# A change to a kernel

A Trainium2 kernel in raw Bass. Each change is traced through the code before it is run; then its result is given, and at the end why.

## The inputs

From the reference program:

~~~python
D_MODEL = 1024
BATCH = 1
SEQ = 128
DEPTH = 2
DEC_BATCH = 1
DEC_SEQ = 256
PAST_LEN = 128
GRID_W = 64
N_MIXERS = 2
N_DIFF = (DEPTH + 1) // 2
N_MLA = DEPTH // 2
N_MOD = 9
D_FF = 2816
DIFF_HEADS = 8
DIFF_HD = 64
DIFF_VD = 2 * DIFF_HD
MLA_HEADS = 16
MLA_NOPE = 64
MLA_ROPE = 32
MLA_QK = MLA_NOPE + MLA_ROPE
MLA_VD = 64
Q_RANK = 768
KV_RANK = 256
ROPE_THETA = 10000.0
EPS = 1e-6
Q_BLOCK = 128
DIFF_SCALE = DIFF_HD ** -0.5
MLA_SCALE = MLA_QK ** -0.5
kernel_name = "diffmla_macaron_adaln_prefix_step"
~~~

The reference program's inputs, by name, type and shape:

~~~text
x_prompt: float32 [1, 128, 1024]
x_sample: float32 [1, 256, 1024]
c: float32 [1, 1024]
cache_diff_k: float32 [1, 1, 128, 8, 2, 64]
cache_diff_v: float32 [1, 1, 128, 8, 128]
cache_mla_ckv: float32 [1, 1, 128, 256]
cache_mla_kpe: float32 [1, 1, 128, 32]
c_ctx: float32 [1024]
w_mod: float32 [2, 1024, 9216]
b_mod: float32 [2, 9216]
norm_g: float32 [2, 3, 1024]
ffn_w_in: float32 [2, 2, 1024, 5632]
ffn_w_out: float32 [2, 2, 2816, 1024]
diff_w_qkv: float32 [1, 1024, 3072]
diff_q_norm: float32 [1, 64]
diff_k_norm: float32 [1, 64]
diff_lambda: float32 [1, 4, 64]
diff_subln: float32 [1, 128]
diff_w_o: float32 [1, 1024, 1024]
mla_w_down: float32 [1, 1024, 1056]
mla_q_a_norm: float32 [1, 768]
mla_kv_a_norm: float32 [1, 256]
mla_w_q_up: float32 [1, 768, 1536]
mla_w_kv_up: float32 [1, 256, 2048]
mla_q_norm: float32 [1, 96]
mla_k_norm: float32 [1, 96]
mla_w_o: float32 [1, 1024, 1024]
~~~

## The kernel

This version passes the check below. Parts that the changes do not touch are left out, as marked.

~~~python
import math
from contextlib import ExitStack
import concourse.bass as bass
from concourse import mybir
import numpy as np
F32 = mybir.dt.float32
F32R = mybir.dt.float32r
ALU = mybir.AluOpType
ACT = mybir.ActivationFunctionType
AX = mybir.AxisListType
D = 1024
FF = 2816
P = 128
KD = D // P
KF = FF // P
T = 384
# ... lines 17 to 20 left out
NB = T // P
EPS = 1e-6
DEPTH = 2
DIFF_HEADS, DIFF_HD, DIFF_VD = 8, 64, 128
MLA_HEADS, NOPE, ROPE, MLA_VD = 16, 64, 32, 64
QK = NOPE + ROPE
Q_RANK, KV_RANK = 768, 256
# ... lines 28 to 30 left out
ROW = 512
# ... lines 32 to 54 left out
        for ph, count in (("in", KF), ("out", 2 * KD)):
# ... lines 56 to 69 left out
def build_step(nc, d, o):
    ctx = ExitStack()
    with ctx:
        def sem(name):
            return ctx.enter_context(nc.semaphore(name))
        def sb(name, shape, dt=F32, where=ctx):
            return where.enter_context(nc.sbuf_tensor(name, shape, dt))
# ... lines 77 to 81 left out
            kvk_hi = sb("kvk_hi", [P, 4, ROW], F32R, part)
        hx_hi = sb("hx_hi", [P, KD, TX], F32R)
# ... lines 84 to 88 left out
                kvk_raw = sb("kvk_raw", [P, 4, ROW], where=part2)
            kvk_lo = sb("kvk_lo", [P, 4, ROW], F32R, part)
# ... lines 91 to 96 left out
        hf = sb("hf", [P, 4, T])
# ... lines 98 to 113 left out
        epsc = sb("epsc", [P, 1])
# ... lines 115 to 123 left out
        ropes = sb("ropes", [P, 2, 2, 64 + ROPE])
        gq = sb("gq", [P, 2, DIFF_HD])
        gm = sb("gm", [P, 2, QK])
# ... lines 127 to 147 left out
            kck = sb("kck", [P, 2, P], where=part)
            kck_hi = sb("kck_hi", [P, 2, P], F32R, part)
# ... lines 150 to 188 left out
            kpg = sb("kpg", [P, 4, ROPE], where=part)
            kps = sb("kps", [P, 4, ROPE], where=part)
            kpss = sb("kpss", [P, 4], where=part)
            kraw = sb("kraw", [P, 2, ROW], where=part)
            kss0 = sb("kss0", [P, 16], where=part)
            krms0 = sb("krms0", [P, 16], where=part)
            kr0 = sb("kr0", [P, 16], where=part)
# ... lines 196 to 203 left out
                mq = sb("mq", [P, 2, NB, T], where=part2)
# ... lines 205 to 213 left out
        ksq0 = mkT[:, 10:12, :]
        k_spill = nc.dram_tensor("k_spill", [P, 2, ROW], F32, kind="Internal").ap()
        k_stage = wm[:, 3, :].rearrange("p (h c) -> p h c", h=2)
        def mkn(half, slot):
            if half == 0:
                return mk0[:, slot]
            return mk1a[:, slot] if slot < 3 else mk1b[:]
# ... lines 221 to 276 left out
        h_ctx = sem("h_ctx")
        h_ctx_act = sem("h_ctx_act")
        h_hi_done = sem("h_hi_done")
# ... lines 280 to 324 left out
        mproj_free = sem("mproj_free")
# ... lines 326 to 334 left out
        msq_done = sem("msq_done")
        mred_done = sem("mred_done")
        mrms_done = sem("mrms_done")
        mheads = sem("mheads")
# ... lines 339 to 343 left out
        vck_lo_done = sem("vck_lo_done")
        kvv_in = sem("kvv_in")
# ... lines 346 to 363 stand in the diff
        ms_ready = sem("ms_ready")
        mnm_ready = sem("mnm_ready")
# ... lines 366 to 386 left out
        PLAIN = {1: 0, 4: 1}
# ... lines 388 to 395 left out
        CTX_COUNT = {}
# ... lines 397 to 400 left out
        def context_done(n, k):
            on_act, count = CTX_COUNT[n, k]
# ... lines 403 to 484 left out
        def _(sp):
            def load(n, name, i, at):
                slot, width = n % SLOTS, PHASE[name, i][2]
                if n >= SLOTS:
                    sp.wait_ge(panel_used, n - SLOTS + 1)
                sp.dma_start(w_raw[:, slot, 0:width], src_of(name, i)[at]).then_inc(w_loaded[slot], 16)
            def load_mod(q):
                j = q - FIRST_MODS
                if j >= WM_SLOTS:
                    sp.wait_ge(mod_step, 2 * (j - WM_SLOTS + 1))
                sp.dma_start(wm[:, j % WM_SLOTS, :], d["w_mod"][j]).then_inc(wm_loaded[j % WM_SLOTS], 16)
            sp.dma_start(cond_raw, d["condT"]).then_inc(condT_in, 16)
            sp.dma_start(x[:, 0:KD // 2, :], d["xT"][:, 0:KD // 2, :]).then_inc(x_half_in, 16)
            sp.dma_start(x[:, KD // 2:KD, :], d["xT"][:, KD // 2:KD, :]).then_inc(x_in, 16)
            for k in range(KD):
                sp.dma_start(wm_first[:, k], d["w_mod_first"][k]).then_inc(wmf_loaded[k], 16)
                if k == 0:
                    load(0, "in", 0, 0)
                elif k == 2:
                    load(1, "in", 0, 1)
            load(2, "in", 0, 2)
            sp.dma_start(cond[:], d["cond"]).then_inc(cond_in, 16)
            sp.wait_ge(ss_ready, 1)
            asked = FIRST_MODS
            for name, i, count, width in _ORDER:
                base = PHASE[name, i][0]
                if (name, i) == ("in", 1):
                    sp.wait_ge(out_done, 16)
                for m in range(count):
# ... lines 514 to 523 stand in the diff
                        sp.dma_start(vck[:], d["cache_ckv"]).then_inc(vck_in, 16)
                    while asked < MODS and (MOD_AT[asked] <= n + 3 or asked < FIRST_MODS + WM_SLOTS) and (
                            asked < FIRST_MODS + WM_SLOTS or MOD_AT[asked - WM_SLOTS] <= n - SLOTS - 1) and (
# ... lines 527 to 530 left out
            for k in range(0, KD - 2, 2):
                sp.wait_ge(x_done, RES_BASE["out", 3] + k + 2)
                sp.dma_start(o["yT"][k:k + 2].rearrange("k p t -> p k t"), x[:, k:k + 2, :]).then_inc(y_done, 16)
            sp.wait_ge(x_done, RES_BASE["out", 3] + KD - 1)
            sp.dma_start(o["yT"][KD - 2], x[:, KD - 2, :]).then_inc(y_done, 16)
            sp.wait_ge(x_last, 1)
            sp.dma_start(o["yT"][KD - 1][:, LAT], x[:, KD - 1, LAT]).then_inc(y_done, 16)
            sp.wait_ge(x_done, RES_BASE["out", 3] + KD)
            sp.dma_start(o["yT"][KD - 1][:, CTX], x[:, KD - 1, CTX]).then_inc(y_done, 16)
            sp.wait_ge(y_done, 16 * (KD // 2 + 2))
        @block.gpsimd
        def _(pool):
# ... lines 543 to 551 left out
            for h in range(DIFF_HEADS):
# ... lines 553 to 555 left out
                pool.wait_ge(orin_ready, h + 1)
                if h >= 2:
                    pool.wait_ge(oT_ready, h - 1)
# ... lines 559 to 564 stand in the diff
                name, i, width = PANEL[n]
                slot = n % SLOTS
                act.wait_ge(w_loaded[slot], 16 * (n // SLOTS + 1))
                if n >= SLOTS:
                    act.wait_ge(panel_used, n - SLOTS + 1)
                nc.scalar.activation(w_hi[:, slot, 0:width], w_raw[:, slot, 0:width], ACT.Copy).then_inc(w_hi_done, 1)
            def high_of(name, i, k):
                high(PHASE[name, i][0] + k)
            def high_half(n, half):
# ... lines 574 to 578 left out
                nc.scalar.activation(w_hi[:, slot, cols], w_raw[:, slot, cols], ACT.Copy).then_inc(
                    w_hi_done if half else half_hi, 1)
            def root(n):
                act.wait_ge(ss_ready, n + 1)
                ss = ps[:, 4:4 + NB, T] if n in PLAIN else ps[:, 6, T:T + NB]
                nc.scalar.activation(std[:], ss, ACT.Sqrt, bias=epsc[:, 0:1],
                                     scale=1.0 / D).then_inc(std_ready, 1)
            def latents(n, k, gm, shift):
# ... lines 587 to 589 left out
                nc.scalar.activation(temp(n, k)[:, LAT], temp(n, k)[:, LAT], ACT.Identity, bias=shift,
                                     scale=gm).then_inc(h_lat, 1)
            def contexts(n, k, gm, shift):
                act.wait_ge(h_tmp, lat_val(n, k))
                nc.scalar.activation(temp(n, k)[:, CTX], temp(n, k)[:, CTX], ACT.Identity, bias=shift,
                                     scale=gm).then_inc(h_ctx_act, 1)
            def h_high(n, k):
                act.wait_ge(h_lat, lat_val(n, k))
                act.wait_ge(*context_done(n, k))
                nc.scalar.activation(h_hi[:, k, :], temp(n, k), ACT.Copy).then_inc(h_hi_done, 1)
            def cached_keys(half):
                act.wait_ge(mod_step, mods_before("in", 1, 0))
                act.wait_ge(cached_k, half + 1)
                nc.scalar.activation(k_stage[:, half, :], ps[:, CACHED_BANK[half], :], ACT.Copy).then_inc(k_staged, 1)
            def cached_values(half):
                act.wait_ge(mod_step, 2 * (MODS - FIRST_MODS))
                act.wait_ge(cached_v, half + 1)
                nc.scalar.activation(mv_all[:, 0, half * ROW:(half + 1) * ROW], ps[:, CACHED_BANK[half], :],
                                     ACT.Copy).then_inc(mv_done, 1)
            def norm(n, layer, part):
# ... lines 610 to 612 left out
                for b in range(NB):
                    blk = slice(b * P, (b + 1) * P)
                    c = 1 if b < 2 else 0
                    act.wait_ge(blk_tmp, NB * i + b + 1)
                    nc.scalar.activation(h_hi[:, 0, blk], temp(n, 0)[:, blk], ACT.Identity,
                                         bias=modc[:, shift, c:c + 1], scale=gmul[:, 0, c:c + 1]).then_inc(blk_hi, 1)
                for k in range(1, KD):
# ... lines 620 to 639 stand in the diff
                nc.scalar.activation(condT[:, :, 0:2], cond_raw, ACT.Silu).then_inc(condT_ready, 1)
                for k in range(KD):
                    if k == 0:
                        act.wait_ge(x_half_in, 16)
                    elif k == KD // 2:
                        act.wait_ge(x_in, 16)
                    nc.scalar.activation(squares_all[:, k, :], x[:, k, :], ACT.Square).then_inc(x_squared, 1)
                def copied(k):
# ... lines 648 to 650 left out
                    nc.scalar.activation(rowm[:, k % 2, :], ps[:, rows_bank(k), 0:2 * P],
                                         ACT.Copy).then_inc(rows_copied, 1)
# ... lines 653 to 661 left out
                nc.scalar.activation(sqacc[:], ps[:, 6, 0:T], ACT.Copy).then_inc(rb_ready, 1)
# ... lines 663 to 678 left out
            def xg_high(n, k):
                act.wait_ge(shift_ready, 2 * DEFER[n] + 1)
                for s, seg in SEGS:
                    ins = nc.scalar.activation(xg_of(n)[0][:, k, seg], x[:, k, seg], ACT.Copy, scale=gmul[:, k, s:s + 1])
                ins.then_inc(xg_hi_done, 1)
            def late_norm(f, n, layer, part):
# ... lines 685 to 690 left out
                nc.scalar.activation(sqacc[:], ps[:, 6, 0:T], ACT.Copy).then_inc(rb_ready, 1)
# ... lines 692 to 703 left out
                for m in range(2):
                    act.wait_ge(scaled_out, 2 * DEFER[n] + m + 1)
                    for s, seg in SEGS:
                        ins = nc.scalar.activation(sg[:, m, seg], sg[:, m, seg], ACT.Silu, bias=wshift[:, m, s:s + 1])
                    ins.then_inc(silu_done, 1)
                for m in range(2):
                    act.wait_ge(prod_ready, KF * f + m + 1)
                    nc.scalar.activation(g_hi[:, m, :], prod[:, m, :], ACT.Copy).then_inc(g_hi_done, 1)
            def squares(rb, k):
# ... lines 713 to 715 left out
                nc.scalar.activation(square[:] if k else sqacc[:], x[:, k, :], ACT.Square).then_inc(x_squared, 1)
            def ffn_in(f, start=0):
                base = PHASE["in", f][0]
                for m in range(start, KF):
# ... lines 720 to 724 left out
                    nc.scalar.activation(g_hi[:, m, :], prod[:, m % 2, :], ACT.Copy).then_inc(g_hi_done, 1)
            def ffn_out(f, late=None):
                base = PHASE["out", f][0]
                if f < 3:
                    nc.scalar.activation(var[:], var[:], ACT.Sqrt)
# ... lines 730 to 738 stand in the diff
                    if j == 2 * KD - 1 and f in (0, 2):
                        high_half(base + j + 2, 0)
                    if j % 2 and f < 3:
# ... lines 742 to 746 left out
                elif f < 3:
                    high_half(base + 2 * KD + 1, 1)
            def wo(l, late):
                base = PHASE["wo", l][0]
                nc.scalar.activation(var[:], var[:], ACT.Sqrt)
# ... lines 752 to 761 left out
            def diff():
                U = 2 * DIFF_HEADS
                base = PHASE["qkv", 0][0]
                def exps(u):
                    act.wait_ge(nm_ready, u + 1)
                    for j, (qb, at, slots) in enumerate(pieces(u)):
                        cols = slice(at, at + len(slots) * P)
                        for c in range(2):
                            n = 2 * j + c
                            nc.scalar.activation(e[:, u % 3, c, cols], ps[:, 2 * (u % 2) + c, cols], ACT.Exp,
                                                 bias=nm[:, u % 3, n:n + 1],
# ... lines 773 to 779 left out
                def head_roots(c):
                    act.wait_ge(red_done, c + 1)
                    nc.scalar.activation(rms[:, 0:24], ssq[:, 0:24], ACT.Sqrt, bias=epsc[:, 0:1],
                                         scale=1.0 / DIFF_HD).then_inc(rms_done, 1)
# ... lines 784 to 801 left out
                def out_head(h):
                    act.wait_ge(oT_ready, h + 1)
                    nc.scalar.activation(wo_from(0, h)[0], ps[:, 6, 0:T], ACT.Copy,
                                         scale=subg[:, 0:1]).then_inc(oT_hi, 1)
# ... lines 806 to 868 left out
            def mla():
                def rounded(j):
                    act.wait_ge(cT_ready, j + 1)
                    act.wait_ge(panel_used, PHASE["down", 0][0] + (5 if j < 4 else 6))
                    if j >= 6:
                        nc.scalar.activation(ckvo[:, j - 6, :], ps[:, C_BANK[j], CTX], ACT.Copy,
                                             scale=gdown[:, j:j + 1]).then_inc(ckv_out, 1)
                    nc.scalar.activation(h_hi[:, j, :], ps[:, C_BANK[j], 0:T], ACT.Copy,
                                         scale=gdown[:, j:j + 1]).then_inc(cT_hi, 1)
                def q_squares(c):
# ... lines 879 to 882 left out
                    nc.scalar.activation(msq3[:, :, 0:T], ps[:, b0:b0 + 3, 0:T], ACT.Square).then_inc(msq_done, 1)
                def q_roots(c):
# ... lines 885 to 887 left out
                    for b in range(NB):
                        ins = nc.scalar.activation(rms[:, 4 * b:4 * b + 4], ssq[:, 4 * b:4 * b + 4], ACT.Sqrt,
                                                   bias=qeps[:, b:b + 1], scale=1.0 / QK)
                    ins.then_inc(mrms_done, 1)
                def key_squares(half):
# ... lines 893 to 898 left out
                    nc.scalar.activation(msq3, ps[:, b0:b0 + 3, :], ACT.Square).then_inc(msq_done, 1)
                def key_roots(half):
                    act.wait_ge(mred_done, 5 + half)
                    nc.scalar.activation(rms[:, 0:24], ssq[:, 0:24], ACT.Sqrt, bias=epsc[:, 0:1],
                                         scale=1.0 / QK).then_inc(mrms_done, 1)
                def values(half, slot):
# ... lines 905 to 908 left out
                    nc.scalar.activation(mv_all[:, slot, half * ROW:(half + 1) * ROW], ps[:, V_BANKS[half][slot], :],
                                         ACT.Copy).then_inc(mv_done, 1)
                def evac(t):
                    act.wait_ge(mtr_ready, TURN_COUNT[t])
                    src = ps[0:QK, TURN_BANK[t], :].rearrange("p (h t) -> p h t", h=4)
                    if t < 12:
                        nc.scalar.activation(mdst(t), src, ACT.Copy).then_inc(mtr_act, 1)
                    else:
                        act.wait_ge(kgain_ready, 1)
                        nc.scalar.activation(mdst(t), src, ACT.Copy, scale=kgain[:, 0:1]).then_inc(mtr_act, 1)
                down = PHASE["down", 0][0]
                high_of("down", 0, 3)
                high_of("down", 0, 4)
                act.wait_ge(panel_used, down + 3)
# ... lines 923 to 929 stand in the diff
                for j in range(4):
                    rounded(j)
                high(qpanel(1, 0))
                act.wait_ge(panel_used, down + 6)
                nc.scalar.activation(cn[:, 2, 2 * DOWN:D], ps[:, 2, 0:D - 2 * DOWN], ACT.Copy).then_inc(cn_done, 1)
                nc.scalar.activation(cn[:, 0:2, 2 * DOWN:D], ps[:, 6:8, 0:D - 2 * DOWN], ACT.Copy).then_inc(cn_done, 1)
# ... lines 936 to 941 left out
                nc.scalar.activation(kvstd[:], dss[:, :, 2], ACT.Sqrt, bias=epsc[:, 0:1],
                                     scale=1.0 / KV_RANK).then_inc(kvstd_ready, 1)
# ... lines 944 to 959 left out
                evac(0)
                evac(1)
# ... lines 962 to 969 stand in the diff
                evac(4)
                evac(5)
# ... lines 972 to 993 left out
                def exps(u):
# ... lines 995 to 997 left out
                    for j, (qb, at, slots) in enumerate(mla_pieces(u)):
                        cols = slice(at, at + len(slots) * P)
                        nc.scalar.activation(me[:, u % 4, cols], ps[:, u % 4, cols], ACT.Exp,
                                             bias=nm[:, u % 4, j:j + 1],
                                             accum_out=rs[:, u % 4, j:j + 1]).then_inc(mexp_done, 1)
                def evac_aT(u):
# ... lines 1004 to 1007 left out
                    nc.scalar.activation(maT[:, u % 4, 0:n], ps[:, 4 + u % 2, 0:n], ACT.Copy).then_inc(mat_done, 1)
# ... lines 1009 to 1055 left out
        def _(v):
# ... lines 1057 to 1115 left out
            def reciprocal(n):
                v.wait_ge(std_ready, n)
                nc.vector.reciprocal(rstd[:], std[:]).then_inc(root_ready, 1)
# ... lines 1119 to 1243 left out
            def late_norm(f, n, layer, part):
# ... lines 1245 to 1260 left out
                for m in range(2):
                    v.wait_ge(silu_done, KF * f + m + 1)
                    for s, seg in SEGS:
                        ins = nc.vector.scalar_tensor_tensor(prod[:, m, seg], prod[:, m, seg],
# ... lines 1265 to 1271 left out
            def add_square(rb, k):
# ... lines 1273 to 1275 left out
                nc.vector.tensor_tensor(sqacc[:], sqacc[:], square[:], ALU.add).then_inc(sq_added, 1)
            def update(k, bank, final=False):
                for s, seg in reversed(SEGS):
                    ins = nc.vector.scalar_tensor_tensor(x[:, k, seg], ps[:, bank, seg], gres[:, k, s:s + 1],
                                                         x[:, k, seg], ALU.mult, ALU.add)
                    if final and s:
                        ins.then_inc(x_last, 1)
                ins.then_inc(x_done, 1)
            def ffn_in(f, start=0):
                base = PHASE["in", f][0]
                for m in range(start, KF):
# ... lines 1287 to 1298 left out
                    nc.vector.tensor_tensor(g_lo[:, m, :], prod[:, m % 2, :], g_hi[:, m, :].bitcast(F32),
                                            ALU.subtract).then_inc(g_ready, 1)
            def ffn_out(f, layer, part, after, late=None):
                base, rb = PHASE["out", f][0], RES_BASE["out", f]
                for j in range(2 * KD):
# ... lines 1304 to 1310 left out
                            shift_columns(late, *after)
                    if j % 2 == 0 and after:
                        if k > 1:
# ... lines 1314 to 1328 stand in the diff
                        v.wait_ge(vck_hi_done, 1)
                        nc.vector.tensor_tensor(vck_lo[:], vck[:], vck_hi[:].bitcast(F32),
                                                ALU.subtract).then_inc(vck_lo_done, 1)
                        v.wait_ge(kvv_hi_done, 1)
                        nc.vector.tensor_tensor(kvv_lo[:], kvv_raw[:], kvv_hi[:].bitcast(F32),
                                                ALU.subtract).then_inc(kvv_lo_done, 1)
# ... lines 1335 to 1339 left out
                if late:
                    add_square(rb, KD - 1)
                    xg_low(late, KD - 1)
                    reciprocal(late)
                    low(base + 2 * KD + 1)
                elif after:
# ... lines 1346 to 1383 left out
            count = [0]
            def step(ins):
                count[0] += 1
                ins.then_inc(dve, 1)
                v.wait_ge(dve, count[0])
            def rope(X, groups, half, off, blk):
                r = 4 * half
                cos = ropes[:, 0, blk, off:off + r].unsqueeze(1).to_broadcast([P, groups, r])
                sin = ropes[:, 1, blk, off:off + r].rearrange("p (c h f) -> p c h f", c=2, h=2)
                a1 = t1[:, 0:groups, 0:r]
                b1 = t2[:, 0:groups, 0:r]
                X4 = X.rearrange("p g (c h f) -> p g c h f", c=2, h=2)
                B4 = b1.rearrange("p g (c h f) -> p g c h f", c=2, h=2)
                nc.vector.tensor_tensor(a1, X, cos, ALU.mult)
                for h in range(2):
                    sh = sin[:, :, h, :].unsqueeze(1).to_broadcast([P, groups, 2, half])
# ... lines 1400 to 1515 left out
            def rope_heads(t4):
                cos = ropes[:, 0, :, 64:64 + ROPE].unsqueeze(2).to_broadcast([P, 2, 4, ROPE])
                X = t4[:, 0:2, :, NOPE:QK]
                hf_flat = hf[:].rearrange("p a t -> p (a t)")
                a1, b1 = (hf_flat[:, at:at + 8 * ROPE].rearrange("p (b g e) -> p b g e", b=2, g=4) for at in (0, 2 * T))
                nc.vector.tensor_tensor(a1, X, cos, ALU.mult)
                for b in range(2):
                    X4 = t4[:, b, :, NOPE:QK].rearrange("p g (c h f) -> p g c h f", c=2, h=2)
                    B4 = b1[:, b].rearrange("p g (c h f) -> p g c h f", c=2, h=2)
                    sin = ropes[:, 1, b, 64:64 + ROPE].rearrange("p (c h f) -> p c h f", c=2, h=2)
                    for h in range(2):
                        sh = sin[:, :, h, :].unsqueeze(1).to_broadcast([P, 4, 2, 8])
                        ins = nc.vector.tensor_tensor(B4[:, :, :, h, :], X4[:, :, :, 1 - h, :], sh, ALU.mult)
                step(ins)
                return nc.vector.tensor_tensor(X, a1, b1, ALU.add)
            def mla():
# ... lines 1532 to 1541 left out
                def q_sums(c):
                    v.wait_ge(msq_done, c + 1)
                    nc.vector.tensor_reduce(ssq[:, 0:12].rearrange("p (b g) -> p b g", b=NB),
                                            msq3[:, :, 0:T].rearrange("p b (g e) -> p b g e", g=4), AX.X,
                                            ALU.add).then_inc(mred_done, 1)
                def q_scaled(c):
# ... lines 1548 to 1553 left out
                    nc.vector.tensor_tensor(mq[:, c % 2].rearrange("p b (g e) -> p b g e", g=4),
                                            ps[:, b0:b0 + 3, 0:T].rearrange("p b (g e) -> p b g e", g=4),
                                            r4.unsqueeze(3).to_broadcast([P, NB, 4, QK]),
                                            ALU.mult).then_inc(mproj_free, 1)
                def q_heads(c):
                    t4 = mq[:, c % 2].rearrange("p b (g e) -> p b g e", g=4)
                    g4 = gm[:, 0, NOPE:QK].unsqueeze(1).unsqueeze(1).to_broadcast([P, NB, 4, ROPE])
                    v.wait_ge(mproj_free, c + 1)
                    step(nc.vector.tensor_tensor(t4[:, :, :, NOPE:QK], t4[:, :, :, NOPE:QK], g4, ALU.mult))
                    rope_heads(t4).then_inc(mheads, 1)
                def key_sums(half):
                    v.wait_ge(msq_done, 5 + half)
                    s3 = ssq[:, 0:24].rearrange("p (b g) -> p b g", b=3)
                    step(nc.vector.tensor_reduce(s3, msq3.rearrange("p b (g e) -> p b g e", g=8), AX.X, ALU.add))
                    nc.vector.tensor_tensor(s3, s3, kpss[:, 1:4].unsqueeze(2).to_broadcast([P, 3, 8]),
                                            ALU.add).then_inc(mred_done, 1)
                def key_inverse(half):
                    v.wait_ge(mrms_done, 5 + half)
                    step(nc.vector.reciprocal(rinv[:, 0:24], rms[:, 0:24]))
                r3 = rinv[:, 0:24].rearrange("p (b g) -> p b g", b=3)
                def key_nope(half, slot):
                    nc.vector.tensor_tensor(mkn(half, slot)[:, :, 0:NOPE],
                                            ps[:, K_BANKS[half][slot], :].rearrange("p (g e) -> p g e", g=8),
                                            r3[:, slot - 1, :].unsqueeze(2).to_broadcast([P, 8, NOPE]),
                                            ALU.mult).then_inc(kbank_free, 1)
                def key_rope(half):
                    for b in range(1, 4):
                        ins = nc.vector.tensor_tensor(mkn(half, b)[:, :, NOPE:QK],
                                                      kpg[:, b, :].unsqueeze(1).to_broadcast([P, 8, ROPE]),
# ... lines 1583 to 1597 stand in the diff
                    if t < 12:
                        nc.vector.tensor_copy(mdst(t), src).then_inc(mtr_dve, 1)
                    else:
# ... lines 1601 to 1615 left out
                step(nc.vector.tensor_tensor(dtot[:], dss[:, :, 0], dss[:, :, 1], ALU.add))
                nc.vector.tensor_scalar(qeps[:], dtot[:], EPS / Q_RANK, EPS * EPS, ALU.mult,
                                        ALU.add).then_inc(qeps_ready, 1)
# ... lines 1619 to 1622 left out
                step(nc.vector.reciprocal(kvr[:], kvstd[:]))
                nc.vector.tensor_tensor(cks, cn[:, :, Q_RANK:D], kvr[:].unsqueeze(2).to_broadcast([P, NB, KV_RANK]),
# ... lines 1625 to 1632 left out
                q_heads(0)
# ... lines 1634 to 1636 left out
                q_heads(1)
                v.wait_ge(kpe_ready, 2)
                step(nc.vector.tensor_tensor(kps[:], kpe[:], kpe[:], ALU.mult))
                step(nc.vector.tensor_reduce(kpss[:], kps[:], AX.X, ALU.add))
                step(nc.vector.tensor_tensor(kpg[:], kpe[:],
                                             gm[:, 1, NOPE:QK].unsqueeze(1).to_broadcast([P, 4, ROPE]), ALU.mult))
                for b in range(2):
                    rope(kpg[:, 1 + b:2 + b, :], 1, 8, 64, b)
                cached_sums()
                low(qpanel(3, 0))
# ... lines 1647 to 1663 stand in the diff
                    key_nope(0, slot)
                key_rope(0)
                key_sums(1)
# ... lines 1667 to 1673 left out
                def top(u):
                    v.wait_ge(ms_ready, u + 1)
                    for j, (qb, at, slots) in enumerate(mla_pieces(u)):
                        ins = nc.vector.tensor_reduce(nm[:, u % 4, j:j + 1], ps[:, u % 4, at:at + len(slots) * P],
                                                      AX.X, ALU.max, negate=True)
                    ins.then_inc(mnm_ready, 1)
                def scale(u):
                    n = len(mla_pieces(u))
                    v.wait_ge(mexp_done, mla_exps(u))
                    step(nc.vector.reciprocal(ri[:, u % 4, 0:n], rs[:, u % 4, 0:n]))
                    if u >= 2:
                        v.wait_ge(mt_ready, u - 1)
                    for j, (qb, at, slots) in enumerate(mla_pieces(u)):
                        cols = slice(at, at + len(slots) * P)
                        ins = nc.vector.tensor_scalar(ma[:, u % 2, cols], me[:, u % 4, cols],
                                                      ri[:, u % 4, j:j + 1], None, ALU.mult)
                    ins.then_inc(ma_done, 1)
# ... lines 1691 to 1724 left out
            nc.vector.tensor_reduce(lams[:], lamt, AX.X, ALU.add).then_inc(lam_step, 1)
# ... lines 1726 to 1742 left out
        def _(pe):
# ... lines 1744 to 1747 left out
            def sum_squares(n):
# ... lines 1749 to 1752 left out
                for b in range(NB):
                    col = T + (0 if n in PLAIN else b)
                    out = ps[:, 4 + b if n in PLAIN else 6, col:col + 1]
# ... lines 1756 to 1763 stand in the diff
                    for term in range(3):
                        cached(n, 0, 0, term)
                    cached(n, 0, 1, 0)
# ... lines 1767 to 1771 left out
            def broadcast(n):
# ... lines 1773 to 1776 left out
                if n in PLAIN:
                    nc.tensor.matmul(ps[:, FIRST_BANK, 0:P], rstd[:, 0:1].to_broadcast([P, P]), ident[:], start=True,
                                     stop=True).then_inc(bc_first, 1)
                for b in range(NB):
                    mm = nc.tensor.matmul(ps[:, 6, b * P:(b + 1) * P], rstd[:, b:b + 1].to_broadcast([P, P]),
                                          ident[:], start=True, stop=True)
                mm.then_inc(bc_ready, 1)
            def cached(n, half, kk, term):
                if n == 1:
                    left, right = kck_lo if term == 2 else kck_hi, kvk_lo if term == 1 else kvk_hi
# ... lines 1787 to 1790 left out
                if kk == 1 and term == 2:
                    mm.then_inc(cached_k if n == 1 else cached_v, 1)
# ... lines 1793 to 1992 left out
            def project(n, kh, per, width, hk, banks, first, last, waits=None, fresh=None, beside=None):
                for kk in range(per):
# ... lines 1995 to 2002 left out
                    for blk in range(NB):
                        out, cols = ps[:, banks[blk], 0:width], slice(blk * P, (blk + 1) * P)
                        if fresh is not None and k == 0:
                            at = NB * PLAIN[fresh] + blk + 1
                            hi, lo = w_tile(n % SLOTS, kk, width)
                            pe.wait_ge(blk_hi, at)
# ... lines 2009 to 2012 left out
                            pe.wait_ge(blk_lo, at)
# ... lines 2014 to 2023 left out
            def turn_heads(t):
# ... lines 2025 to 2027 left out
                elif t not in (6, 10):
# ... lines 2029 to 2039 left out
            def diff():
                base = PHASE["qkv", 0][0]
                for c in range(5):
                    if c >= 2:
                        pe.wait_ge(proj_free, c - 1)
# ... lines 2045 to 2050 stand in the diff
                U = 2 * DIFF_HEADS
                def scores(u):
                    h = u // 2
# ... lines 2054 to 2056 left out
                    elif u == 1:
# ... lines 2058 to 2063 left out
                    for qb, at, slots in pieces(u):
                        n = len(slots) * P
                        for c in range(2):
                            r = slice(DIFF_HD * c, DIFF_HD * (c + 1))
                            mm = nc.tensor.matmul(ps[:, 2 * (u % 2) + c, at:at + n], dqT[r, h, qb * P:(qb + 1) * P],
# ... lines 2069 to 2174 left out
            def mla():
# ... lines 2176 to 2270 left out
                pe.wait_ge(mproj_free, 2)
                q_part(3, 0, 0)
                pe.wait_ge(mheads, 2)
# ... lines 2274 to 2283 left out
                pe.wait_ge(mproj_free, 3)
# ... lines 2285 to 2291 left out
                pe.wait_ge(mproj_free, 4)
# ... lines 2293 to 2297 left out
                pe.wait_ge(mheads, 3)
                pe.wait_ge(kbank_free, 3)
                turn_of(6)
                pe.wait_ge(mv_done, 6)
                turn_of(7)
# ... lines 2303 to 2308 stand in the diff
                for t, free in ((14, 6), (15, 7), (16, 8), (17, 12), (18, 13), (19, 14)):
                    pe.wait_ge(*turned(free))
                    turn_of(t)
                pe.wait_ge(mheads, 4)
# ... lines 2313 to 2315 left out
                def scores(u):
# ... lines 2317 to 2319 left out
                    for qb, at, slots in mla_pieces(u):
                        n = len(slots) * P
                        mm = nc.tensor.matmul(ps[:, u % 4, at:at + n], mqT[:, h, qb * P:(qb + 1) * P],
                                              mkT[0:QK, h, slots[0] * P:slots[0] * P + n], start=True, stop=True)
# ... lines 2324 to 2332 left out
                def values(w):
# ... lines 2334 to 2336 left out
                    for qb, at, slots in mla_pieces(2 * w):
                        for kb, slot in enumerate(slots):
                            for u in (2 * w, 2 * w + 1):
                                h = mla_head(u)
                                row = MLA_VD * (u % 2)
                                mm = nc.tensor.matmul(ps[row:row + MLA_VD, 6 + (w // 2) % 2, qb * P:(qb + 1) * P],
                                                      mv_all[:, slot, h * MLA_VD:(h + 1) * MLA_VD],
                                                      maT[:, u % 4, at + kb * P:at + (kb + 1) * P], start=kb == 0,
# ... lines 2345 to 2359 left out
                for u in range(U):
# ... lines 2361 to 2364 left out
                    elif u == 8:
                        pe.wait_ge(*turned(27))
                    if u >= 4 and u % 4 == 0:
                        values(u // 2 - 2)
                        if u + 4 < U:
                            values(u // 2 - 1)
# ... lines 2371 to 2376 stand in the diff
                        values(U // 2 - 3)
                values(U // 2 - 2)
                values(U // 2 - 1)
# ... lines 2380 to 2394 left out
def rope_table():
    out = np.zeros((2, 2, P, 64 + ROPE), np.float32)
    tok = np.arange(256)
    for off, r in ((0, 64), (64, ROPE)):
        half = r // 4
        n = r // 2
        freqs = (np.float32(10000.0) ** (-np.arange(0, n, 2, dtype=np.float32) / np.float32(n))).astype(np.float32)
        for c, pos in enumerate((tok // 64, tok % 64)):
            ang = (pos.astype(np.float32)[:, None] * freqs[None, :]).astype(np.float32)
            cos, sin = np.cos(ang), np.sin(ang)
            for h in range(2):
                at = off + c * 2 * half + h * half
# ... lines 2407 to 2466 left out
~~~

## The check

Each version is built for the chip and then run in the instruction-level simulator with its race detector on. The run must end, and the outputs must be finite and agree with the reference within bounds. A version can fail by a data race, a semaphore race, a deadlock, NaN or inf, wrong values, a read of memory that it has not written, or a refusal by the build. The simulator fills memory that was never written with NaN and refuses most reads of bytes that still belong to an earlier tile.

## Change 1, to the kernel above

~~~diff
--- before.py
+++ after.py
@@ -346,18 +346,16 @@
         kvv_hi_done = sem("kvv_hi_done")
         kvv_lo_done = sem("kvv_lo_done")
         cached_v = sem("cached_v")
-        kck_in = sem("kck_in")
-        kck_hi_done = sem("kck_hi_done")
-        kck_lo_done = sem("kck_lo_done")
-        kvk_in = sem("kvk_in")
+        cached_k_in = sem("cached_k_in")
+        kck_rounded = sem("kck_rounded")
         kvk_hi_done = sem("kvk_hi_done")
         kvk_lo_done = sem("kvk_lo_done")
         cached_k = sem("cached_k")
         k_staged = sem("k_staged")
         k_spilled = sem("k_spilled")
-        k0_squared = sem("k0_squared")
-        k0_summed = sem("k0_summed")
-        k0_rooted = sem("k0_rooted")
+        k0_root = sem("k0_root")
+        k0_keys = sem("k0_keys")
+        late_heads = sem("late_heads")
         mtr_ready = sem("mtr_ready")
         mtr_act = sem("mtr_act")
         mtr_dve = sem("mtr_dve")
@@ -514,10 +512,10 @@
                     n = base + m
                     if n >= SLOTS:
                         load(n, name, i, m)
-                    if (name, i, m) == ("out", 0, 6):
+                    if (name, i, m) == ("out", 0, 3):
                         sp.wait_ge(lam_step, 2)
-                        sp.dma_start(kvk_raw[:], d["w_kvk"]).then_inc(kvk_in, 16)
-                        sp.dma_start(kck[:], d["cache_ckv"]).then_inc(kck_in, 16)
+                        sp.dma_start(kvk_raw[:], d["w_kvk"]).then_inc(cached_k_in, 16)
+                        sp.dma_start(kck[:], d["cache_ckv"]).then_inc(cached_k_in, 16)
                     if (name, m) == ("down", 0):
                         sp.wait_ge(mod_step, 2 * (MODS - FIRST_MODS))
                         sp.dma_start(kvv_raw[:], d["w_kvv"]).then_inc(kvv_in, 16)
@@ -559,6 +557,42 @@
                 nc.gpsimd.tensor_tensor(onrm[:, h % 2], oraw[:, h % 2],
                                         orin[:, h % 2, :].unsqueeze(2).to_broadcast([P, NB, DIFF_VD]),
                                         ALU.mult).then_inc(on_done, 1)
+            count = [0]
+            def step(ins):
+                count[0] += 1
+                ins.then_inc(late_heads, 1)
+                pool.wait_ge(late_heads, count[0])
+            def q_heads(c):
+                t4 = mq[:, c % 2].rearrange("p b (g e) -> p b g e", g=4)
+                g4 = gm[:, 0, NOPE:QK].unsqueeze(1).unsqueeze(1).to_broadcast([P, NB, 4, ROPE])
+                cos = ropes[:, 0, :, 64:64 + ROPE].unsqueeze(2).to_broadcast([P, 2, 4, ROPE])
+                X = t4[:, 0:2, :, NOPE:QK]
+                hf_flat = hf[:].rearrange("p a t -> p (a t)")
+                a1, b1 = (hf_flat[:, at:at + 8 * ROPE].rearrange("p (b g e) -> p b g e", b=2, g=4) for at in (T, 3 * T))
+                pool.wait_ge(mproj_free, c + 1)
+                step(nc.gpsimd.tensor_tensor(t4[:, :, :, NOPE:QK], t4[:, :, :, NOPE:QK], g4, ALU.mult))
+                nc.gpsimd.tensor_tensor(a1, X, cos, ALU.mult)
+                for b in range(2):
+                    X4 = t4[:, b, :, NOPE:QK].rearrange("p g (c h f) -> p g c h f", c=2, h=2)
+                    B4 = b1[:, b].rearrange("p g (c h f) -> p g c h f", c=2, h=2)
+                    sin = ropes[:, 1, b, 64:64 + ROPE].rearrange("p (c h f) -> p c h f", c=2, h=2)
+                    for h in range(2):
+                        sh = sin[:, :, h, :].unsqueeze(1).to_broadcast([P, 4, 2, 8])
+                        ins = nc.gpsimd.tensor_tensor(B4[:, :, :, h, :], X4[:, :, :, 1 - h, :], sh, ALU.mult)
+                step(ins)
+                nc.gpsimd.tensor_tensor(X, a1, b1, ALU.add).then_inc(mheads, 1)
+            def cached_key(half):
+                r0 = kr0[:, 8 * half:8 * half + 8]
+                nc.gpsimd.tensor_tensor(mkn(half, 0)[:, :, 0:NOPE], kraw[:, half, :].rearrange("p (g e) -> p g e", g=8),
+                                        r0.unsqueeze(2).to_broadcast([P, 8, NOPE]), ALU.mult)
+                nc.gpsimd.tensor_tensor(mkn(half, 0)[:, :, NOPE:QK], kpg[:, 0, :].unsqueeze(1).to_broadcast([P, 8, ROPE]),
+                                        r0.unsqueeze(2).to_broadcast([P, 8, ROPE]), ALU.mult).then_inc(k0_keys, 1)
+            q_heads(2)
+            pool.wait_ge(k0_root, 4)
+            cached_key(0)
+            q_heads(3)
+            pool.wait_ge(msq_done, 4)
+            cached_key(1)
         @block.scalar
         def _(act):
             def high(n):
@@ -620,20 +654,18 @@
                     latents(n, k, gmul[:, k, 1:2], modc[:, shift + k, 1:2])
                     if k == 1:
                         contexts(n, k, gmul[:, k, 0:1], modc[:, shift + k, 0:1])
-                    if k == 3:
-                        if n == 1:
-                            cached_keys(0)
-                        else:
-                            cached_values(0)
+                    if k == 3 and n == 4:
+                        cached_values(0)
                     h_high(n, k)
                     if k == (5 if n == 1 else 3):
                         high_of(*norms[n], 2)
                     if k == 4 and n == 4:
                         cached_values(1)
-                    elif k == 4:
-                        cached_keys(1)
-                        act.wait_ge(k_staged, 2)
-                        act.dma_start(k_spill, k_stage).then_inc(k_spilled, 16)
+                if n == 1:
+                    cached_keys(0)
+                    cached_keys(1)
+                    act.wait_ge(k_staged, 2)
+                    act.dma_start(k_spill, k_stage).then_inc(k_spilled, 16)
             def first_norm():
                 act.wait_ge(condT_in, 16)
                 act.wait_ge(condT_zero, 1)
@@ -730,9 +762,10 @@
                 for j in range(2 * KD):
                     if base + j + 2 < PANELS and j < 2 * KD - 1:
                         high(base + j + 2)
-                    if j == 2 * KD - 3 and f == 0:
-                        act.wait_ge(kvk_in, 16)
-                        nc.scalar.activation(kvk_hi[:], kvk_raw[:], ACT.Copy).then_inc(kvk_hi_done, 1)
+                    if j in (6, 8) and f == 0:
+                        act.wait_ge(cached_k_in, 32)
+                        nc.scalar.activation(kvk_hi[:, j - 6:j - 4], kvk_raw[:, j - 6:j - 4],
+                                             ACT.Copy).then_inc(kvk_hi_done, 1)
                     if j == 2 * KD - 1 and f == 2:
                         act.wait_ge(kvv_in, 16)
                         nc.scalar.activation(kvv_hi[:], kvv_raw[:], ACT.Copy).then_inc(kvv_hi_done, 1)
@@ -923,7 +956,7 @@
                 nc.scalar.activation(cn[:, :, 0:DOWN], ps[:, 0:3, 0:DOWN], ACT.Copy).then_inc(cn_done, 1)
                 high_of("down", 0, 5)
                 act.wait_ge(mla_in, 32)
-                nc.scalar.activation(ksq0, kraw[:], ACT.Square).then_inc(k0_squared, 1)
+                nc.scalar.activation(ksq0, kraw[:], ACT.Square).then_inc(k0_root, 1)
                 act.wait_ge(panel_used, down + 4)
                 nc.scalar.activation(cn[:, :, DOWN:2 * DOWN], ps[:, 3:6, 0:DOWN], ACT.Copy).then_inc(cn_done, 1)
                 high(qpanel(0, 0))
@@ -962,8 +995,8 @@
                 high(qpanel(3, 1))
                 evac(2)
                 q_squares(2)
-                act.wait_ge(k0_summed, 1)
-                nc.scalar.activation(krms0[:], kss0[:], ACT.Sqrt, bias=epsc[:, 0:1], scale=1.0 / QK).then_inc(k0_rooted, 1)
+                act.wait_ge(k0_root, 2)
+                nc.scalar.activation(krms0[:], kss0[:], ACT.Sqrt, bias=epsc[:, 0:1], scale=1.0 / QK).then_inc(k0_root, 1)
                 evac(3)
                 q_roots(2)
                 high(kvpanel(0, 0))
@@ -1314,15 +1347,17 @@
                             add_square(rb, k - 1)
                         if late and k:
                             xg_low(late, k - 1)
-                    if j == 2 * KD - 1 and f == 0:
-                        v.wait_ge(kck_in, 16)
-                        nc.vector.tensor_copy(kck_hi[:], kck[:]).then_inc(kck_hi_done, 1)
-                        v.wait_ge(kck_hi_done, 1)
+                    if j in (8, 10) and f == 0:
+                        part = slice(j - 8, j - 6)
+                        v.wait_ge(kvk_hi_done, j // 2 - 3)
+                        nc.vector.tensor_tensor(kvk_lo[:, part], kvk_raw[:, part], kvk_hi[:, part].bitcast(F32),
+                                                ALU.subtract).then_inc(kvk_lo_done, 1)
+                    elif j == 12 and f == 0:
+                        v.wait_ge(cached_k_in, 32)
+                        nc.vector.tensor_copy(kck_hi[:], kck[:]).then_inc(kck_rounded, 1)
+                        v.wait_ge(kck_rounded, 1)
                         nc.vector.tensor_tensor(kck_lo[:], kck[:], kck_hi[:].bitcast(F32),
-                                                ALU.subtract).then_inc(kck_lo_done, 1)
-                        v.wait_ge(kvk_hi_done, 1)
-                        nc.vector.tensor_tensor(kvk_lo[:], kvk_raw[:], kvk_hi[:].bitcast(F32),
-                                                ALU.subtract).then_inc(kvk_lo_done, 1)
+                                                ALU.subtract).then_inc(kck_rounded, 1)
                     if j == 2 * KD - 1 and f == 2:
                         v.wait_ge(vck_in, 16)
                         nc.vector.tensor_copy(vck_hi[:], vck[:]).then_inc(vck_hi_done, 1)
@@ -1583,15 +1618,9 @@
                                                       r3[:, b - 1, :].unsqueeze(2).to_broadcast([P, 8, ROPE]), ALU.mult)
                     ins.then_inc(mkheads, 1)
                 def cached_sums():
-                    v.wait_ge(k0_squared, 1)
+                    v.wait_ge(k0_root, 1)
                     step(nc.vector.tensor_reduce(kss0[:], ksq0.rearrange("p a (g e) -> p (a g) e", g=8), AX.X, ALU.add))
-                    nc.vector.tensor_scalar(kss0[:], kss0[:], kpss[:, 0:1], None, ALU.add).then_inc(k0_summed, 1)
-                def cached_key(half):
-                    r0 = kr0[:, 8 * half:8 * half + 8]
-                    nc.vector.tensor_tensor(mkn(half, 0)[:, :, 0:NOPE], kraw[:, half, :].rearrange("p (g e) -> p g e", g=8),
-                                            r0.unsqueeze(2).to_broadcast([P, 8, NOPE]), ALU.mult)
-                    nc.vector.tensor_tensor(mkn(half, 0)[:, :, NOPE:QK], kpg[:, 0, :].unsqueeze(1).to_broadcast([P, 8, ROPE]),
-                                            r0.unsqueeze(2).to_broadcast([P, 8, ROPE]), ALU.mult)
+                    nc.vector.tensor_scalar(kss0[:], kss0[:], kpss[:, 0:1], None, ALU.add).then_inc(k0_root, 1)
                 def evac(t):
                     v.wait_ge(mtr_ready, TURN_COUNT[t])
                     src = ps[0:QK, TURN_BANK[t], :].rearrange("p (h t) -> p h t", h=4)
@@ -1647,17 +1676,13 @@
                 low(qpanel(3, 1))
                 q_sums(2)
                 q_scaled(2)
+                v.wait_ge(k0_root, 3)
+                nc.vector.reciprocal(kr0[:], krms0[:]).then_inc(k0_root, 1)
                 low(kvpanel(0, 0))
-                q_heads(2)
-                v.wait_ge(k0_rooted, 1)
-                step(nc.vector.reciprocal(kr0[:], krms0[:]))
-                cached_key(0)
                 low(kvpanel(1, 1))
                 q_sums(3)
                 q_scaled(3)
                 low(kvpanel(0, 1))
-                q_heads(3)
-                cached_key(1)
                 key_sums(0)
                 key_inverse(0)
                 for slot in range(1, 4):
@@ -1756,8 +1781,8 @@
                     mm = nc.tensor.matmul(out, sqacc[:, b * P:(b + 1) * P], ones[:, 0:1], start=True, stop=n not in PLAIN)
                 if n in PLAIN:
                     if n == 1:
-                        pe.wait_ge(kck_lo_done, 1)
-                        pe.wait_ge(kvk_lo_done, 1)
+                        pe.wait_ge(kck_rounded, 2)
+                        pe.wait_ge(kvk_lo_done, 2)
                     else:
                         pe.wait_ge(vck_lo_done, 1)
                         pe.wait_ge(kvv_lo_done, 1)
@@ -2045,6 +2070,8 @@
                     for kh in range(2):
                         n = base + 2 * c + kh
                         pe.wait_ge(w_lo_done, n + 1)
+                        if c == 1:
+                            pe.wait_ge(k_staged, 1)
                         project(n, kh, 4, ROW, 0, tuple(range(3 * (c % 2), 3 * (c % 2) + 3)), kh == 0, kh == 1,
                                 fresh=1 if c == 0 else None,
                                 beside=SIDE_TURNS.get(c))
@@ -2303,6 +2330,7 @@
                 pe.wait_ge(mv_done, 7)
                 turn_of(8)
                 pe.wait_ge(mkheads, 1)
+                pe.wait_ge(k0_keys, 1)
                 turn_of(12)
                 pe.wait_ge(mv_done, 8)
                 turn_of(13)
@@ -2371,6 +2399,7 @@
                     turn(u)
                     for t in CORE_TURNS.get(u, ()):
                         pe.wait_ge(mkheads, 2)
+                        pe.wait_ge(k0_keys, 2)
                         pe.wait_ge(*turned(TURN_FREE[t]))
                         turn_of(t)
                     if u == U - 3:
~~~

### Trace

1. The hunks, in order.
 - Semaphores: seven names go, five come (`cached_k_in`, `kck_rounded`, `k0_root`, `k0_keys`, `late_heads`).
 - SP: the loads of `kvk_raw` and `kck` move from out-panel 6 to 3 and share `cached_k_in`.
 - Pool: gains `step`, `q_heads(2)`, `cached_key(0)`, `q_heads(3)`, `cached_key(1)`; touches `mq`, `hf`, `mkn(half, 0)`, `kraw`, `kpg`, `kr0`.
 - ACT norm: both `cached_keys` copies and the spill move behind the k loop.
 - ACT `ffn_out(0)`: `kvk_hi` is written in two halves at j = 6 and 8.
 - ACT mla: Square and Sqrt now increment `k0_root`.
 - DVE `ffn_out(0)`: `kvk_lo` at j = 8 and 10, `kck` at j = 12.
 - DVE mla: `cached_key`, `q_heads(2)` and `q_heads(3)` leave; the `kr0` reciprocal moves earlier.
 - PE: new counts in `sum_squares`, `k_staged` at c = 1, `k0_keys` at key turns.

2. Shared load semaphore. Two DMAs each add 16 to `cached_k_in`. The Trainium skill on DMA warns that a partial total says nothing about which transfer landed. Both readers wait for 32 (ACT at j = 6 and 8, DVE at j = 12), which is the full sum of both, so no intermediate value is used.

3. Can the earlier load deadlock? SP waits `lam_step` 2 at m = 3 and then issues both loads, before panel base+4 is loaded. ACT at j = 6 first runs `high(base + 8)`, whose load SP issues later still, so the cached loads precede it. The printed lambda reduction stands at the level of the DVE's main sequence, and DVE cannot finish `ffn_out(0)` without panels that SP loads after its wait at m = 6 in the passing version. That reduction must therefore precede the whole call, which serves m = 3 as well. The first increment is in a left-out line. Whether `kvk_raw` shares bytes with an earlier buffer is also left out; `lam_step` still guards it, and `panel_used` base+1 means every in-panel has been consumed by PE.

4. Halves of the weight. ACT j = 6 writes `kvk_hi[:, 0:2]`, count 1; j = 8 writes `2:4`, count 2. DVE j = 8 waits 8//2-3 = 1 and handles `0:2`; j = 10 waits 2 and handles `2:4`. All four rows are covered. PE waits `kvk_lo_done` 2, which follows both highs. `kck_rounded` is 1 after the high and 2 after the low; DVE waits 1 between them and PE waits 2. These close.

5. `part = slice(j - 8, j - 6)` rebinds a parameter of DVE's `ffn_out(f, layer, part, after, late=None)`. Would a later use receive a slice? The gate columns selected by layer and part are needed by the first residual update, before j = 8, and the printed later call uses `*after`. No printed line after j = 8 reads `part`; left-out lines could.

6. `cached_keys` moved behind the loop. Which banks can be hit? `cached` fills a whole bank at n = 1 while `ss` sits in banks 4, 5, 6 and `broadcast` uses 6. In the passing version project c = 0 starts on banks 0-2 at the first `blk_hi`, before ACT's k = 3 copy. Thus two distinct cached banks would have to be 3 and 7. Before the change, c = 1 in banks 3, 4, 5 was held back behind the k = 3 copy by `h_hi` for k ≥ 4, which ACT wrote after that copy; with the copy behind the loop, that is gone.

7. The added line is `pe.wait_ge(k_staged, 1)` at c = 1. It covers half 0 only. If half 0 is bank 3, it is exact; bank 7 is outside 3-5. If the tuple were reversed, the copy of half 1 would collide. `CACHED_BANK` is left out, so no fault can be shown. Later use of bank 7 by side turns needs heads of c = 0, whose roots ACT issues after both copies; `proj_free` similarly protects c ≥ 2. Deadlock is absent: the `mod_step` and `cached_k` values were already reachable before `h_hi` k = 3, which c = 0 requires.

8. `k0_root` chain: ACT Square makes 1; DVE waits 1, its add makes 2; ACT waits 2, Sqrt makes 3; DVE waits 3, reciprocal makes 4; Pool waits 4. Every increment follows a wait for its predecessor. ACT's Sqrt precedes `q_roots(2)`, which DVE's `q_scaled(2)` needs, so the new wait at 3 adds no cycle.

9. `mheads` now has two writers. DVE adds 1 and 2 in `q_heads(0)` and `(1)`. Pool's third follows `mproj_free` 3, which DVE adds in `q_scaled(2)`, after `q_heads(1)`. VectorE is strict FIFO in the Trainium skill on PSUM, so 2 precedes 3. The waits for 2, 3 and 4 cannot be met by the wrong increment.

10. Pool scratch in `hf`. Size is 4·384 = 1536. DVE uses 0-255 and 768-1023; Pool uses 384-639 and 1152-1407. No overlap. In `q_heads(3)` the first `step` returns only after the earlier add, since each core runs its share in order, so `a1` is not overwritten early.

11. Do the cores need barriers? The Trainium skill on GPSIMD says that reads of another core's partitions need one; all these operands keep their partitions. The gain multiply is stepped before `X` is read, and the last sine product is stepped before the add, with `late_heads` 1, 2, 3, 4. All printed operands (`mq`, `hf`, `kraw`, `kpg`, `kr0`, `gm`, `ropes`) are SBUF, so the engine's lack of PSUM access is respected.

12. Inputs of `cached_key`. `kpg[:, 0]` is written and stepped before `cached_sums`, so `k0_root` 4 covers it. `kraw` is covered through ACT's `mla_in` 32. `gm` and `ropes` were read by DVE before `mproj_free` 3. Is key half 1 too early? `q_heads(3)` already waits `mproj_free` 4, which lies behind `msq_done` 4. Half 0 loses only its place after `low(kvpanel(0, 0))`; what lies under `mk0` is left out.

13. Consumers. PE waits `k0_keys` 1 before turn 12, so turns 12-19 are covered. Each core turn waits 2, and Pool's last increment follows both multiplies in order. PE reaches `mheads` 3 after its waits for `mproj_free` 3 and 4, so Pool and PE do not block each other.

14. The riskiest access is PE's c = 1 write to bank 3 against ACT's staged copy, closed by `pe.wait_ge(k_staged, 1)` with half 0 in that bank. The other counts agree, and no printed line leads to a failure. The forecast is a pass, with doubt left for the bank order and hidden aliases.

Verdict before the run: it passes the check (chance of passing: 75 in 100).

### Result

The version failed with a data race.

~~~text
RaceCondition: Single-core race (core 0)
WRITE(hx_hi) without proper synchronization with prior op READ(kvk_hi) which is PE instruction #1684, but this WRITE is only synchronized with PE instructions through #1682.
Prior Instruction I-7777 :  PE Matmult out=[dt.float32@ps_set+3584:[[4096, 128], [1, 512]]] in=[dt.float32r@kvk_hi_set+1024:[[2048, 128], [1, 512]], dt.float32r@kck_lo_set:[[256, 128], [1, 128]]] start_tensor_calc=False stop_tensor_calc=False tile_size=(128, 128) tile_position=(0, 0) 
Current Instruction I-1162 : ACT Activation wait:S[h_ctx]>=12 out=[dt.float32r@hx_hi_set+2240:[[3584, 128], [1, 384]]] in=[dt.float32@hf_set+384:[[1536, 128], [1, 384]], 0, 1, 0] func=ActivationFunctionType.Copy  update:S[h_hi_done]++1
~~~

## Trying a fix

ACT's write of `hx_hi` at 2240 is not ordered after PE #1684, which reads `kvk_hi` at 1024; ACT's synchronization reaches only #1682. The row step of 3584 over `KD` = 8 gives 448, so 2240 is k = 5. The read is row 2 with `kck_lo` and bank 7 (3584 / 512): half 1, kk 0, term 2. The message shows that the two tensors share bytes. Formerly `cached_keys(1)` waited for `cached_k` 2 before `h_high(n, 5)`, and `cached_keys(0)` for count 1 before `h_high(n, 3)`. Moving both calls behind the loop removed those waits, which also guarded the operands. `k_staged` on PE guards only a bank. Both waits must return at their old places, count 1 likely guarding half 0; the copies can stay late.

~~~diff
--- before.py
+++ after.py
@@ -655,6 +655,9 @@
                     if k == 1:
                         contexts(n, k, gmul[:, k, 0:1], modc[:, shift + k, 0:1])
-                    if k == 3 and n == 4:
-                        cached_values(0)
+                    if k == 3:
+                        if n == 1:
+                            act.wait_ge(cached_k, 1)
+                        else:
+                            cached_values(0)
                     h_high(n, k)
                     if k == (5 if n == 1 else 3):
@@ -662,4 +665,6 @@
                     if k == 4 and n == 4:
                         cached_values(1)
+                    elif k == 4:
+                        act.wait_ge(cached_k, 2)
                 if n == 1:
                     cached_keys(0)
~~~

`cached_k` 2 follows the last product of half 1, so `h_high(n, 5)` and later writes come after the reported read; count 1 again precedes k = 3. The passing version had both waits at these points, so a new deadlock is unlikely. The copies and the spill stay behind the loop. Doubt remains about faults further on that this one hid: Pool's late writes, and buffers that may reuse `kraw` or `kpg` before `k0_keys` 2. Chance of passing: 77 in 100.

The patched version passed the check.

The run agrees with the code order, in which ACT's wait for `cached_k` 2 before k = 5 closes the race; the patched version was not run on a chip. The cure may add more order than needed. "Both waits must return" is too strong: the failing run reported no race at k = 3 or 4, and count 1 was a guess at left-out lines. The copies stay late, but ACT again waits for PE inside the loop.

## Why change 1 failed

A wait on an in-order engine guards every later instruction of that engine, not just the copy it was written for. The rule comes from the message and the code; the Trainium skill's big-picture page calls unsynchronised access by two engines a real hazard. Before the change, the wait inside `cached_keys` held the later rounding writes back. On a chip ACT could overwrite weights that PE has yet to read (not run).

The trace in hindsight. Step 6 stopped short. It found that a dependency had left the loop, but followed only PE's bank writes and ACT's PSUM copy, and step 7 closed that pair with `pe.wait_ge(k_staged, 1)`. Neither step listed the moved call's own `act.wait_ge(cached_k, half + 1)` as removed from the loop. Step 7 also overstated its deadlock argument: the old order shows `cached_k` 1 reachable before the k = 3 write, but `cached_keys(1)` ran after `h_high(1, 4)`, so it shows `cached_k` 2 reachable only before the k = 5 write. The runs reported no deadlock.

The printed allocation raised the question: `kvk_hi = sb("kvk_hi", [P, 4, ROW], F32R, part)` is indented under a scope, and `hx_hi = sb("hx_hi", [P, KD, TX], F32R)` follows outside it, so bytes could be reused.

Step 4 checked who writes `kvk_hi` and closed without asking which later write reuses its bytes and whether that write waits for PE's last read. Step 14 accordingly named the wrong riskiest access and left aliases as a general doubt. The message bears out bank 7 from step 6 for this read. The patched version passed with the bank order and Pool's late writes, which the trace and the try had left in doubt, unchanged.

To carry over. When a block with a wait is moved later on an in-order engine, list the instructions now ahead of that wait and check whether any of them, with no other wait to order it, writes bytes that the awaited engine still reads or writes, or reads bytes that it still writes. Include the bytes of a scoped buffer reused under another name.
